# A change to a kernel

A Trainium2 kernel in raw Bass. Each change is traced through the code before it is run; then its result is given, and at the end why.

## The inputs

From the reference program:

~~~python
D_MODEL = 2048
BATCH = 1
SEQ = 512
DEPTH = 1
DEC_BATCH = 8
DEC_SEQ = 1
PAST_LEN = 1024
PAGE_SIZE = 128
MIX_WIDTH = D_MODEL
HEAD_DIM = 128
SB_HEADS = (MIX_WIDTH // 2) // HEAD_DIM
CM_DIM = 128
CM_HEADS = (MIX_WIDTH - SB_HEADS * HEAD_DIM) // CM_DIM
SB_W = SB_HEADS * HEAD_DIM
CM_W = CM_HEADS * CM_DIM
IN_W = 3 * SB_W + 2 * CM_W
CHUNK = 128
Q_BLOCK = 128
D_FF = ((8 * D_MODEL // 3 + 255) // 256) * 256
PLE_DIM = 256
EPS = 1e-6
SB_SCALE = 1.0 / math.sqrt(HEAD_DIM)
SB_BIAS_MIN = 2.0
SB_BIAS_MAX = 8.0
kernel_name = "hymba_stickbreak_chunkmlp_decode_step"
_drawn_inputs = setup_inputs
def setup_inputs(seed: int = 0) -> dict:
    key = jax.random.key(seed)
    ks = jax.random.split(key, 32)
    n_pages = PAST_LEN // PAGE_SIZE
    n_used = DEC_BATCH * n_pages
    n_phys = n_used + max(1, n_used // 4)
    def nrm(k, shape, s):
        return jax.random.normal(k, shape, jnp.float32) * s
    def gain(k, shape):
        return 1.0 + 0.1 * jax.random.normal(k, shape, jnp.float32)
    page_table = jax.random.permutation(ks[4], n_phys)[:n_used].reshape(DEC_BATCH, n_pages).astype(jnp.int32)
    sb_bias = (-jnp.linspace(SB_BIAS_MIN, SB_BIAS_MAX, SB_HEADS, dtype=jnp.float32)[None, :]
               + nrm(ks[25], (DEPTH, SB_HEADS), 0.1))
    return {
        "x_prompt": nrm(ks[0], (BATCH, SEQ, D_MODEL), 1.0),
        "x_sample": nrm(ks[1], (DEC_BATCH, DEC_SEQ, D_MODEL), 1.0),
        "cache_k": nrm(ks[2], (DEPTH, n_phys, PAGE_SIZE, SB_HEADS, HEAD_DIM), 1.0),
        "cache_v": nrm(ks[3], (DEPTH, n_phys, PAGE_SIZE, SB_HEADS, HEAD_DIM), 1.0),
        "page_table": page_table,
        "p_prompt": nrm(ks[5], (DEPTH, BATCH, SEQ, PLE_DIM), 1.0),
        "p_sample": nrm(ks[6], (DEPTH, DEC_BATCH, DEC_SEQ, PLE_DIM), 1.0),
        "g_mix": gain(ks[7], (DEPTH, D_MODEL)),
        "w_in": nrm(ks[8], (DEPTH, D_MODEL, IN_W), D_MODEL ** -0.5),
        "g_q": gain(ks[9], (DEPTH, HEAD_DIM)),
        "g_k": gain(ks[10], (DEPTH, HEAD_DIM)),
        "sb_bias": sb_bias,
        "sgu_ln_g": gain(ks[11], (DEPTH, CM_HEADS, CM_DIM)),
        "sgu_ln_b": nrm(ks[12], (DEPTH, CM_HEADS, CM_DIM), 0.02),
        "w_s": nrm(ks[13], (DEPTH, CM_HEADS, CHUNK, CHUNK), CHUNK ** -0.5),
        "b_s": gain(ks[14], (DEPTH, CM_HEADS, CHUNK)),
        "g_out_sb": gain(ks[15], (DEPTH, SB_W)),
        "g_out_cm": gain(ks[16], (DEPTH, CM_W)),
        "w_out": nrm(ks[17], (DEPTH, MIX_WIDTH, D_MODEL), MIX_WIDTH ** -0.5),
        "g_ffn": gain(ks[18], (DEPTH, D_MODEL)),
        "w_gate": nrm(ks[19], (DEPTH, D_MODEL, D_FF), D_MODEL ** -0.5),
        "w_up": nrm(ks[20], (DEPTH, D_MODEL, D_FF), D_MODEL ** -0.5),
        "w_down": nrm(ks[21], (DEPTH, D_FF, D_MODEL), D_FF ** -0.5),
        "g_ple": gain(ks[22], (DEPTH, D_MODEL)),
        "w_ple_gate": nrm(ks[23], (DEPTH, D_MODEL, D_MODEL), D_MODEL ** -0.5),
        "w_ple_proj": nrm(ks[24], (DEPTH, PLE_DIM, D_MODEL), PLE_DIM ** -0.5),
    }
def setup_inputs(seed=0):
    import zlib
    import numpy as np
    out = dict(_drawn_inputs(seed))
    spreads = {}
    factors = {'sgu_ln_b': 2.908, 'g_ple': 4.359}
    for name, (base, spread) in spreads.items():
        noise = np.random.default_rng([zlib.crc32(name.encode()), seed]).standard_normal(out[name].shape)
        drawn = base * np.exp(spread * noise) if base else spread * noise
        out[name] = __import__('jax').numpy.asarray(drawn.astype(out[name].dtype))
    for name, factor in factors.items():
        out[name] = (out[name] * factor).astype(out[name].dtype)
    return out
~~~

## The kernel

This version passes the check below. Parts that the changes do not touch are left out, as marked.

~~~python
from collections import defaultdict, deque, namedtuple
from contextlib import ExitStack
import concourse.bass as bass
from concourse import mybir
F32 = mybir.dt.float32
F32R = mybir.dt.float32r
I32 = mybir.dt.int32
ALU = mybir.AluOpType
ACT = mybir.ActivationFunctionType
AXIS = mybir.AxisListType
P = 128
D_MODEL = 2048
PROMPT = 512
SAMPLES = 8
TOK = PROMPT + SAMPLES
HALF = TOK // 2
HEADS = 8
# ... lines 18 to 26 left out
U_MLP = HEADS
U_KV = U_MLP + 2 * HEADS
U_OUT = U_KV + 2 * HEADS
U_OUT_SB = U_OUT + 8
U_FFN = U_OUT_SB + 8
# ... lines 32 to 34 left out
U_PROJ = U_LAST_DOWN + FFN_GROUP
# ... lines 36 to 156 left out
    def scalar(u, added, slot, early=False):
# ... lines 158 to 164 left out
    scalar(19, 20, 1, early=True)
# ... lines 166 to 172 left out
    scalar(22, 23, 2, early=True)
# ... lines 174 to 179 left out
    for first, total, free in ((25, 2, 0), (29, 0, 2)):
# ... lines 181 to 192 left out
    scalar(34, 35, 1, early=True)
# ... lines 194 to 229 left out
def v_freed(i):
# ... lines 231 to 238 left out
    return page.add + (0.85 if page.add < U_OUT and (page.add % 2 or page.add < U_KV) else 0.5) + (0.08 if late else 0)
DIAG = lambda kb: slice(kb * P, (kb + 1) * P)
OFF = {0: 512, 1: 1024, 2: 896}
CELLS = 1280
# ... lines 243 to 251 left out
def build(nc, w_units, x_t, p_t, cache_k, cache_v, page_table, g_mix, g_out, g_ffn, g_ple, g_q, g_k,
# ... lines 253 to 257 left out
    with ExitStack() as ctx:
        def sb(name, shape, dt=F32, where=ctx):
            return where.enter_context(nc.sbuf_tensor(name, shape, dt))
        def sem(name):
            return ctx.enter_context(nc.semaphore(name))
        def operand(i, where):
            return [sb(f"op_{half}{i}", [P, GROUPS, HALF], F32R, where=where) for half in ("hi", "lo")]
        with ExitStack() as ffn:
            ops = {i: operand(i, ffn) for i in (0, 1, 2, 5)}
        with ExitStack() as projecting:
# ... lines 268 to 272 left out
        with ExitStack() as ffn:
# ... lines 274 to 279 left out
        with ExitStack() as early:
            k_ring = sb("k_ring", [P, RING, HEADS * P], where=early)
            q_rows = sb("q_rows", [P, HEADS * P], where=early)
            dot_s = sb("dot_s", [P, PAGES * HEADS], where=early)
            acc = sb("acc", [P, HEADS * P], where=early)
            v_ring = sb("v_ring", [P, RING, HEADS * P], where=early)
# ... lines 286 to 292 stand in the diff
            keep_s = sb("keep_s", [P, PAGES * HEADS], where=early)
            chunk_v = sb("chunk_v", [P, HEADS, SAMPLES], where=early)
        with ExitStack() as ffn:
            ops |= {i: operand(i, ffn) for i in (3, 4)}
        h = sb("h", [P, KT, TOK])
        H_KEYS, H_PAGES = 6, 12
        with ExitStack() as first:
            x_sq = sb("x_sq", [P, KT, TOK], where=first)
        with ExitStack() as early:
            q = sb("q", [P, HEADS, TOK], where=early)
            o_cm = sb("o_cm", [P, HEADS, TOK], where=early)
        with ExitStack() as building:
            f = sb("f", [P, KT, TOK], where=building)
        with ExitStack() as ffn:
            ops[6] = operand(6, ffn)
            with ExitStack() as downs:
                t13 = [sb(f"t13_{half}", [P, 2, 2, HALF], F32R, where=downs) for half in ("hi", "lo")]
                t24 = [sb(f"t24_{half}", [P, 2, 2, HALF], F32R, where=downs) for half in ("hi", "lo")]
# ... lines 311 to 317 stand in the diff
        gain_ffn = sb("gain_ffn", [P, KT])
        gain_ple = sb("gain_ple", [P, KT])
        table = sb("table", [1, N_PAGES], I32)
        with ExitStack() as mixer:
            sq = sb("sq", [P, TOK], where=mixer)
# ... lines 323 to 329 stand in the diff
            gain_q = sb("gain_q", [P, 1], where=mixer)
            gain_k = sb("gain_k", [P, 1], where=mixer)
            lng = sb("lng", [P, HEADS], where=mixer)
            lnb = sb("lnb", [P, HEADS], where=mixer)
            bias = sb("bias", [P, HEADS], where=mixer)
            w00 = sb("w00", [P, HEADS], where=mixer)
            dot_pad = sb("dot_pad", [P, 1], where=mixer)
            a_s = sb("a_s", [P, 3, PAGES * HEADS], where=mixer)
            y = sb("y", [P, 2, TOK], where=mixer)
            v_tok = sb("v_tok", [P, 4, P], where=mixer)
            with ExitStack() as mlp:
                vg = sb("vg", [P, TOK], where=mlp)
                ug = sb("ug", [P, TOK], where=mlp)
                w_mix = sb("w_mix", [P, HEADS, P], where=mlp)
# ... lines 344 to 350 stand in the diff
            part = sb("part", [P, 4, HALF], where=ffn)
            b2 = [sb(f"b2_{half}", [P, 2, 2, HALF], F32R, where=ffn) for half in ("hi", "lo")]
            b11 = [sb(f"b11_{half}", [P, 2, HALF], F32R, where=ffn) for half in ("hi", "lo")]
        with ExitStack() as late:
# ... lines 355 to 357 left out
            with ExitStack() as proj_in:
# ... lines 359 to 363 left out
        out_ps = ctx.enter_context(nc.psum_tensor("out_ps", [P, 4, 512], F32))
        pair_ps = ctx.enter_context(nc.psum_tensor("pair_ps", [P, 2, 512], F32))
        tok_mix = ctx.enter_context(nc.psum_tensor("tok_mix", [P, 2, 512], F32))
        tok_ps, mix_ps = tok_mix[:, 0, :], tok_mix[:, 1, :]
# ... lines 368 to 412 left out
        DOWN_BANKS = (bank_x, bank_z, bank_v, bank_x, bank_z, bank_y, bank_v)
# ... lines 414 to 417 left out
        pair_flat = pair_ps[:, :, :].rearrange("p a n -> p (a n)")
# ... lines 419 to 472 left out
        tok_read = sem("tok_read")
        mix_read = sem("mix_read")
        pair_read = sem("pair_read")
        r_done = sem("r_done")
# ... lines 477 to 483 stand in the diff
        masked = sem("masked")
        vec_step = sem("vec_step")
        p_lo_done = sem("p_lo_done")
        op_built = sem("op_built")
# ... lines 488 to 519 left out
        later_ready = sem("later_ready")
# ... lines 521 to 523 left out
        for u in range(U_OUT + 2):
            if u - 1 in SUM_END:
                tok_jobs.append(("later", u - 1))
            if U_MLP + 2 <= u <= U_KV and u % 2 == 0 or U_KV + 2 <= u <= U_OUT and u % 2 == 0:
                tok_jobs.append(("turn", u))
            if U_KV + 3 <= u <= U_OUT + 1 and u % 2 == 1:
# ... lines 530 to 535 left out
        def _(sp):
            def load_unit(u):
                if u >= 2:
                    sp.wait_ge(lo_done, 2 * u - 2)
                src = w_units[u] if u < U_FFN else w_units[U_PROJ + u - U_FFN]
                sp.dma_start(w_raw[:, u % 2, :], src).then_inc(w_in[u % 2], 16)
# ... lines 542 to 570 left out
            for dst, src in ((gain_out[:, :], g_out), (gain_ffn[:, :], g_ffn),
# ... lines 572 to 576 left out
                sp.dma_start(dst, src).then_inc(consts_in, 16)
# ... lines 578 to 580 left out
            for u in range(U_FFN):
# ... lines 582 to 591 left out
                if U_KV + 2 <= u <= U_OUT and u % 2 == 0:
# ... lines 593 to 595 left out
                    sp.wait_ge(out_read, U_KV + 2 * i + 2)
# ... lines 597 to 675 left out
        def _(pool):
            steps = [0]
            def chained(ins):
                steps[0] += 1
                ins.then_inc(pool_step, 1)
                pool.wait_ge(pool_step, steps[0])
            pool.memset(ones[:, :], 1.0).then_inc(ones_built, 1)
            pool.wait_ge(ones_built, 1)
# ... lines 684 to 690 stand in the diff
            chained(pool.affine_select(out=ident[:, :], in_=ones[:, :], compare_op=ALU.is_equal,
                                       fill=0.0, base=0, pattern=[[-1, P]], channel_multiplier=1))
            pool.memset(one[:, :], 1.0).then_inc(built, 1)
            pool.wait_ge(consts_in, CONSTS * 16)
            pool.affine_select(out=w_mix[:, :, :], in_=w_mix[:, :, :], compare_op=ALU.is_ge, fill=0.0,
                               base=0, pattern=[[0, HEADS], [1, P]], channel_multiplier=-1)\
                .then_inc(built, 1)
            def load_v(j):
                page = pool.value_load(table[0:1, j:j + 1], min_val=0, max_val=N_PHYS - 1)
                before, slot_of_v = v_before(j), V_PLAN[j].slot
                if before is None:
# ... lines 702 to 714 left out
            def add_squares(x, total, cols, done=pool_step):
                chained(pool.tensor_tensor(pool_sq[:, cols], x, x, ALU.mult))
                ins = pool.tensor_tensor(total[:, cols], total[:, cols], pool_sq[:, cols], ALU.add)
                if done is pool_step:
# ... lines 719 to 722 left out
            jobs = [(U_OUT + 0.45 if v_before(j) is None else v_freed(v_before(j)), "load", j)
                    for j in range(V_SLOTS, N_PAGES)]
            jobs += [(U_MLP + 3.5 + 2 * i, "mlp", i) for i in range(HEADS)]
            jobs += [(U_KV + 3.97 + 2 * i, "attention", i) for i in range(HEADS - 1)]
# ... lines 727 to 732 left out
            for _, kind, i in sorted(jobs):
# ... lines 734 to 738 left out
                else:
                    pool.wait_ge(tok_read, reads_before("av", U_KV + 3 + 2 * i) + 1)
# ... lines 741 to 749 left out
            pool.tensor_tensor(sb_r[:, PROMPT:TOK], sb_r[:, PROMPT:TOK], y[:, 0, 0:n], ALU.add).then_inc(sb_sum_done, 1)
# ... lines 751 to 790 left out
            for row, half in ((1, 1), (0, 1), (1, 0)):
                pool.dma_start(quarter(row, half), sums_of(q_dram), accum_op=ALU.add).then_inc(merged, 16)
# ... lines 793 to 795 left out
        def _(act):
# ... lines 797 to 799 left out
            def chained(ins):
                steps[0] += 1
                ins.then_inc(act_step, 1)
                act.wait_ge(act_step, steps[0])
            def high_w(u, j):
                cols = slice(j * 8 * P, (j + 1) * 8 * P)
                act.activation(w_hi[:, u % 2, cols], w_raw[:, u % 2, cols], ACT.Copy).then_inc(hi_done, 1)
# ... lines 807 to 812 left out
            def split(dst, src, gain):
                act.activation(dst, src, ACT.Copy, scale=gain).then_inc(x_hi_done, 1)
# ... lines 815 to 826 left out
            def square_head(n, src):
                if n:
                    act.wait_ge(norm_done, n)
                act.activation(sq[:, :], src, ACT.Square).then_inc(sq_done, 1)
            def logits(i):
# ... lines 832 to 834 left out
                chained(act.activation(z[:, 0:1024], pair_flat, ACT.Identity, bias=bias[:, i:i + 1],
                                       scale=SCALE))
                act.activation(z[:, 1024:CELLS], mix_ps[:, 0:CELLS - 1024], ACT.Identity,
                               bias=bias[:, i:i + 1], scale=SCALE).then_inc(z_done, 1)
            def take_turned(u):
# ... lines 840 to 845 stand in the diff
            def soften(jobs):
                for l, zz, _ in jobs:
                    chained(act.activation(l, zz, ACT.Abs))
                for l, _, _ in jobs:
# ... lines 850 to 860 left out
            def weigh_pages(u, n=None):
                pages = [j for j, page in enumerate(V_PLAN) if page.by == "scalar" and page.weigh == u]
                for j in pages if n is None else pages[n:n + 1]:
# ... lines 864 to 866 left out
                    for hd in range(HEADS):
                        values = v_slot(j)[:, hd * P:(hd + 1) * P]
                        at = pg * HEADS + hd
                        ins = act.activation(values, values, ACT.Copy, scale=a_s[:, b % 3, at:at + 1])
# ... lines 871 to 879 left out
            def weigh_residual(k):
# ... lines 881 to 884 left out
                act.activation(f[:, k, :], h[:, k, :], ACT.Copy, scale=gain_ffn[:, k:k + 1]).then_inc(f_done, 1)
# ... lines 886 to 912 left out
            for u in range(1, U_FFN):
# ... lines 914 to 934 left out
                elif u <= U_KV:
# ... lines 936 to 947 left out
                    if u == U_KV:
                        load_ln_exp()
                elif u < U_OUT and u % 2 == 1:
                    i = (u - U_KV - 1) // 2
# ... lines 952 to 966 left out
                elif u <= U_OUT:
                    i = (u - U_KV - 2) // 2
# ... lines 969 to 975 left out
                    soften([(soft[:, :], z[:, :], soft_done)] + sample_job(u))
                    if i:
                        act.wait_ge(av_ready, i)
                    else:
# ... lines 980 to 985 stand in the diff
                    act.activation(z[:, :], z[:, :], ACT.Exp).then_inc(a_done, 1)
                else:
                    split_w(u + 1)
                if u == U_OUT + 3:
# ... lines 990 to 995 stand in the diff
                        if k >= 2:
                            weigh_residual(k - 2)
                if u == U_OUT_SB + 2:
                    act.wait_ge(p_in, 16)
                    act.wait_ge(v_out, 16 * HEADS)
                    for k in range(2):
                        act.activation(p_hi[:, k, :], p_raw[:, k, :], ACT.Copy).then_inc(p_hi_done, 1)
# ... lines 1003 to 1013 left out
            def take_proj(n):
# ... lines 1015 to 1017 left out
                act.activation(halves(proj_stage[:, n % STAGES, :]), tile_ps(n), ACT.Copy).then_inc(proj_taken, 1)
            def high_op(i, g, src, built_at):
                act.wait_ge(op_built, built_at + g + 1)
                act.activation(ops[i][0][:, 4 * g:4 * g + 4, :], src, ACT.Copy).then_inc(op_hi_done, 1)
            def after_end(end):
                act.wait_ge(ended, end)
            def high(job, dst, src):
                act.wait_ge(ended, FREED[job])
                act.activation(dst, src, ACT.Copy).then_inc(hi_done, 1)
# ... lines 1027 to 1057 left out
            def copy_part(n, acc):
                act.activation(part[:, n, :], acc, ACT.Copy).then_inc(copied, 1)
            def pair_of_tiles(item, acc, begun=False):
# ... lines 1061 to 1063 left out
                if not begun:
# ... lines 1065 to 1074 left out
                    if building:
                        c = (v - 1) % 2
                        act.wait_ge(act_built, 4 * (v - 1) + 2)
                        act.activation(t13[0][:, :, c, :], halves(yg[:, 0, :]), ACT.Copy).then_inc(act_hi_done, 1)
# ... lines 1079 to 1082 left out
                    if building:
                        act.wait_ge(act_built, 4 * (v - 1) + 4)
                        act.activation(t24[0][:, :, c, :], yg[:, :, 0:HALF], ACT.Copy).then_inc(act_hi_done, 1)
# ... lines 1086 to 1097 left out
                if up:
                    act.wait_ge(up_done, v + 1)
                    c = v % 2
                    if v < BUILT_UPS:
                        act.activation(b11[0][:, c, :], yg[:, 0, 0:HALF], ACT.Copy).then_inc(act_hi_done, 1)
                        act.activation(b2[0][:, :, c, :], halves(yg[:, 1, :]), ACT.Copy).then_inc(act_hi_done, 1)
                    else:
                        act.activation(act_hi[:, 2 * c:2 * c + 2, :], yg[:, :, :], ACT.Copy).then_inc(act_hi_done, 1)
                else:
# ... lines 1107 to 1111 left out
                    act.activation(yg[:, 1, HALF:TOK], part[:, 2, :], ACT.Silu, scale=-1.0).then_inc(silu_done, 1)
            def down_tiles(item):
                for k in range(DOWN_JOBS):
                    u, i = k // UNIT_JOBS, DOWN_ORDER[k % UNIT_JOBS]
                    after_end(item.end + k + 1)
                    if i not in (5, 2):
# ... lines 1118 to 1123 left out
                        act.activation(stage(n), DOWN_BANKS[i], ACT.Copy).then_inc(copies_staged, 1)
# ... lines 1125 to 1220 left out
        def _(dve):
            count = {}
            def chained(ins, done=vec_step):
                count[done.name] = count.get(done.name, 0) + 1
                ins.then_inc(done, 1)
                dve.wait_ge(done, count[done.name])
            def low_w(u, j):
                dve.wait_ge(hi_done, 2 * u + j + 1)
                cols = slice(j * 8 * P, (j + 1) * 8 * P)
                dve.tensor_tensor(w_lo[:, u % 2, cols], w_raw[:, u % 2, cols], w_hi[:, u % 2, cols],
                                  ALU.subtract).then_inc(lo_done, 1)
            n_split = [0]
            def low_x(slot, src, gain):
                n_split[0] += 1
                dve.wait_ge(x_hi_done, n_split[0])
                dve.scalar_tensor_tensor(out=x_lo[:, slot, :], in0=src, scalar=gain, in1=x_hi[:, slot, :],
                                         op0=ALU.mult, op1=ALU.subtract).then_inc(x_lo_done, 1)
# ... lines 1238 to 1265 left out
            def keep_sample(b):
# ... lines 1267 to 1269 left out
                chained(dve.scalar_tensor_tensor(out=z_s[:, :], in0=z_s[:, :], scalar=0.0,
                                                 in1=soft_s[:, :], op0=ALU.min, op1=ALU.subtract))
# ... lines 1272 to 1274 left out
                for pg in range(PAGES - 3, -1, -1):
                    chained(dve.tensor_tensor(page(soft_s, pg), page(soft_s, pg + 1), page(keep_s, pg + 1),
                                              ALU.add), keep_s_done if pg == 0 else vec_step)
            def take_values(u):
                for n, (v_u, b) in enumerate(V_UNITS):
                    if v_u == u:
# ... lines 1281 to 1284 left out
                        else:
                            dve.wait_ge(v_read, n)
                            dve.tensor_tensor(sums, sums, o_s_ps(u, b), ALU.add).then_inc(v_read, 1)
            def weigh_page(j):
# ... lines 1289 to 1293 left out
                chained(dve.tensor_tensor(values, values, weights, ALU.mult), v_weighed)
            def add_page(j):
# ... lines 1296 to 1298 left out
                chained(dve.tensor_tensor(total, total, v_slot(j), ALU.add), v_added)
            def pages_of(u, early=False):
                for j, page in enumerate(V_PLAN):
                    if page.by == "vector" and page.weigh == u and not early:
                        weigh_page(j)
                    if page.add == u and page.early == early and not is_first(j):
                        add_page(j)
            def weigh_sample(b):
                dve.wait_ge(later_s_ready, b + 1)
                count[tok_read.name] = reads_before("later", SUM_END[b])
                chained(dve.tensor_tensor(z_s[:, :], z_s[:, :], tok_ps[:, 0:PAGES * HEADS], ALU.subtract),
                        tok_read)
                chained(dve.tensor_copy(dot_pad[:, :], z_s[:, 0:1]), arg_s_done)
            def diagonal(x):
                return x[:, 0:PROMPT].rearrange("p (c n) -> p c n", c=4)
            causal4 = causal[:, :].unsqueeze(1).to_broadcast([P, 4, P])
            def keep_head(i):
                dve.wait_ge(soft_done, i + 1)
                chained(dve.scalar_tensor_tensor(out=keep[:, :], in0=z[:, :], scalar=0.0, in1=soft[:, :],
# ... lines 1318 to 1328 stand in the diff
                chained(dve.tensor_tensor(z[:, 1024:CELLS], z[:, 1024:CELLS], mix_ps[:, 0:CELLS - 1024],
                                          ALU.subtract), arg_done)
            def mask_weights(i):
                dve.wait_ge(a_done, i + 1)
                chained(dve.tensor_tensor(diagonal(z), diagonal(z), causal4, ALU.mult), masked)
            def out_tile(n, r):
# ... lines 1335 to 1338 left out
                chained(dve.tensor_tensor(h[:, m, :], h[:, m, :], sq[:, :], ALU.add),
                        h_final if n >= KT else vec_step)
            dve.wait_ge(gain_in, 16)
            for k in range(KT):
                low_x(k, h[:, k, :], gain_mix[:, k:k + 1])
                if k == 0:
                    dve.wait_ge(first_hi_done, 1)
                    dve.tensor_tensor(w_lo[:, 0, 0:FIRST_COLS], w_raw[:, 0, 0:FIRST_COLS], w_hi[:, 0, 0:FIRST_COLS],
                                      ALU.subtract).then_inc(first_lo_done, 1)
                if k == 1:
                    dve.wait_ge(hi_done, 1)
                    dve.tensor_tensor(w_lo[:, 0, FIRST_COLS:8 * P], w_raw[:, 0, FIRST_COLS:8 * P],
                                      w_hi[:, 0, FIRST_COLS:8 * P], ALU.subtract).then_inc(lo_done, 1)
# ... lines 1352 to 1355 left out
            for k in range(2, KT, 2):
                dve.wait_ge(sq_done, k + 2)
                chained(dve.tensor_tensor(x_sq[:, 0:2, :], x_sq[:, 0:2, :], x_sq[:, k:k + 2, :], ALU.add))
            chained(dve.tensor_tensor(x_r[:, :], x_sq[:, 0, :], x_sq[:, 1, :], ALU.add), sum_done)
# ... lines 1360 to 1363 left out
            for u in range(1, U_FFN):
# ... lines 1365 to 1369 left out
                def score_next(early=False):
                    if pages and not (early and pages[0] % PAGES in (0, PAGES - 1)):
                        score_page(pages.pop(0))
                take_values(u - 1)
                if u <= U_OUT:
                    if t > U_KV and t % 2 == 1 and t > U_KV + 2:
                        dve.wait_ge(v_out, 16 * ((t - U_KV - 1) // 2))
# ... lines 1377 to 1421 left out
                elif u <= U_OUT and u % 2 == 0:
                    i = (u - U_KV - 2) // 2
# ... lines 1424 to 1443 left out
                if U_KV < u < U_OUT and u % 2 == 1:
                    i = (u - U_KV - 1) // 2
                    if u > U_KV + 1:
                        low_w(u + 1, 0)
                        low_w(u + 1, 1)
                    pages_of(u, early=True)
# ... lines 1450 to 1462 left out
                if u in SB_SPLITS:
                    for k in SB_SPLITS[u]:
                        low_x(k, q[:, k, :], gain_out[:, k:k + 1])
                if u in SUM_END and u <= U_KV:
# ... lines 1467 to 1472 stand in the diff
                    for k in range(2):
                        dve.wait_ge(p_hi_done, k + 1)
# ... lines 1475 to 1480 stand in the diff
            def low(job, src):
                dve.wait_ge(hi_done, JOB0 + job + 1)
                dve.tensor_tensor(slot(w_lo, job), src, slot(w_hi, job), ALU.subtract).then_inc(lo_done, 1)
            def low_blocks(job, src):
                dve.wait_ge(hi_done, JOB0 + job + 1)
                dve.tensor_tensor(as_blocks(slot(w_lo, job)), src, as_blocks(slot(w_hi, job)), ALU.subtract)\
# ... lines 1487 to 1489 left out
            def add_weights(dst, x, w, op=ALU.add):
                dve.tensor_tensor(dst, x, w, op).then_inc(w_summed, 1)
            def low_pair(item, k):
                src = {0: raw(item.loads), 3: raw(item.loads + 3), 4: raw(item.loads + 1),
                       6: raw(item.loads + 2)}
                low(item.jobs + k, src[k] if k in src else w_sum[:, :])
# ... lines 1496 to 1504 left out
            def down_sums(item, u, n):
                h0, total = item.loads + 2 * u, as_blocks(down_sum(u))
                if n == 0:
# ... lines 1508 to 1512 left out
                    add_weights(blocks_of(h0 + 1, 0), blocks_of(h0, 0), blocks_of(h0 + 1, 0), ALU.subtract)
                elif n == 1:
                    after_low(item.jobs + UNIT_JOBS * u + 2)
                    add_weights(total, total, blocks_of(h0, 0), ALU.subtract)
                else:
                    after_low(item.jobs + UNIT_JOBS * u + 4)
                    add_weights(total, blocks_of(h0, 1), total, ALU.subtract)
# ... lines 1520 to 1556 left out
            def join(dst, x, w):
                dve.tensor_tensor(dst, x, w, ALU.add).then_inc(joined, 1)
            def pair_of_tiles(item, after, acc, begun=False):
# ... lines 1560 to 1565 left out
                if building:
                    dve.wait_ge(act_hi_done, his + 1)
                    dve.tensor_tensor(b11[1][:, c, :], y11, b11[0][:, c, :], ALU.subtract).then_inc(act_lo_done, 1)
                    dve.wait_ge(act_lo_done, lows + 1)
                    dve.tensor_tensor(y11, y12, y11, ALU.subtract).then_inc(act_built, 1)
                    dve.wait_ge(act_built, built + 1)
                    dve.tensor_tensor(y12, y22, y12, ALU.subtract).then_inc(act_built, 1)
# ... lines 1573 to 1575 left out
                if not begun:
                    low_pair(item, 3)
                    last_sum(item)
                    if building:
# ... lines 1580 to 1583 left out
                        dve.tensor_tensor(y11, y22, y11, ALU.subtract).then_inc(act_built, 1)
                        dve.wait_ge(act_built, built + 3)
                        dve.tensor_tensor(y21, y21, y11, ALU.subtract).then_inc(act_built, 1)
# ... lines 1587 to 1608 left out
                if up:
                    dve.wait_ge(ended, item.end + 7)
                    dve.scalar_tensor_tensor(out=y21, in0=x_acc, scalar=-1.0, in1=y21,
                                             op0=ALU.mult, op1=ALU.mult).then_inc(up_read, 1)
                    dve.scalar_tensor_tensor(out=y22, in0=part[:, 2, :], scalar=-1.0, in1=y22,
                                             op0=ALU.mult, op1=ALU.mult).then_inc(up_done, 1)
                begin(after, 3)
                if up and v >= BUILT_UPS:
                    n = v % 2
                    dve.wait_ge(act_hi_done, 4 * BUILT_UPS + v - BUILT_UPS + 1)
                    dve.tensor_tensor(act_lo[:, 2 * n:2 * n + 2, :], yg[:, :, :], act_hi[:, 2 * n:2 * n + 2, :],
                                      ALU.subtract).then_inc(act_lo_done, 1)
            def add_outputs(item, u, n):
# ... lines 1622 to 1624 left out
                dve.tensor_tensor(stage(k), stage(k), (bank_y, bank_v)[n], ALU.add).then_inc(sums_staged, 1)
# ... lines 1626 to 1647 left out
            def scale_op(half_k, half_t, g):
                x = quad(half_k, half_t, g)
                r = h_r[:, half_t * HALF:(half_t + 1) * HALF].unsqueeze(1).to_broadcast([P, 4, HALF])
                dve.tensor_tensor(x, x, r, ALU.mult).then_inc(op_built, 1)
# ... lines 1652 to 1719 left out
            for j in range(2 * FFN_GROUP):
                for k in range(2 * j, 2 * j + 2):
# ... lines 1722 to 1724 left out
                    dve.tensor_tensor(halves(h[:, k, :]), halves(h[:, k, :]), last_ps(k), ALU.add).then_inc(taken, 1)
# ... lines 1726 to 1730 left out
            for m in range(KT - 1):
# ... lines 1732 to 1734 left out
                dve.tensor_tensor(halves(y_gate[:, :]), tile_ps(m), halves(h_r[:, :]), ALU.mult).then_inc(taken, 1)
# ... lines 1736 to 1739 left out
            for a in range(2):
                half = slice(a * HALF, (a + 1) * HALF)
                dve.wait_ge(ended, GATE.end + KT + a)
                dve.tensor_tensor(y_gate[:, half], tile_ps(KT - 1)[:, a, :], h_r[:, half], ALU.mult).then_inc(taken, 1)
# ... lines 1744 to 1747 left out
        def _(pe):
            def block_products(u, blk, t, hi, lo, first, last):
                cols = slice(blk * P, (blk + 1) * P)
                terms = ((w_hi, hi), (w_hi, lo), (w_lo, hi))
                for n, (w, x) in enumerate(terms):
                    for a in range(2):
                        mm = pe.matmul(out_ps[:, 2 * (t % 2) + a, 0:HALF], w[:, u % 2, cols],
                                       x[:, a * HALF:(a + 1) * HALF],
                                       start=first and n == 0, stop=last and n == len(terms) - 1)
                if last:
                    mm.then_inc(out_done, 1)
# ... lines 1759 to 1780 left out
            def sum_features(x, ready, done, reader):
                pe.wait_ge(ready, done)
                wait_free(pair_free, reader)
                for a in range(2):
                    mm = pe.matmul(pair_ps[:, a, 0:HALF], ones[:, :], x[:, a * HALF:(a + 1) * HALF],
                                   start=True, stop=True)
                return mm
            def sum_head(n):
                sum_features(sq, sq_done, X_SQUARES + n + 1, (ln_done, n + 1)).then_inc(ms_ready, 1)
            def turn(src, u, ready, done):
                pe.wait_ge(ready, done)
                pe.wait_ge(tok_read, reads_before("turn", u))
                for c in range(4):
                    mm = pe.transpose(tok_ps[:, c * P:(c + 1) * P], src[:, c * P:(c + 1) * P], ident[:, :])
                mm.then_inc(turned, 1)
            def mix(i):
# ... lines 1797 to 1799 left out
                for c in range(4):
                    mm = pe.matmul(mix_ps[:, c * P:(c + 1) * P], v_tok[:, c, :], w_mix[:, i, :],
                                   start=True, stop=True)
                mm.then_inc(mixed, 1)
            def scores(i):
# ... lines 1805 to 1807 left out
                for kb in range(4):
                    key = k_head[:, kb * P:(kb + 1) * P]
                    mm = pe.matmul(pair_flat[:, DIAG(kb)], key, q[:, i, kb * P:(kb + 1) * P],
                                   start=True, stop=True)
                for kb in range(3):
                    n = (3 - kb) * P
                    key = k_head[:, kb * P:(kb + 1) * P]
                    dst = mix_ps[:, 0:n] if kb == 1 else pair_flat[:, OFF[kb]:OFF[kb] + n]
# ... lines 1816 to 1837 stand in the diff
                for kb in range(4):
                    pe.matmul(tok_ps[:, DIAG(kb)], v_tok[:, kb, :], z[:, DIAG(kb)], start=kb == 0,
                              stop=False, skip_group_check=True)
                for kb in range(3):
                    n = (3 - kb) * P
                    mm = pe.matmul(tok_ps[:, PROMPT - n:PROMPT], v_tok[:, kb, :], z[:, OFF[kb]:OFF[kb] + n],
                                   start=False, stop=kb == 2, skip_group_check=True)
                mm.then_inc(av_ready, 1)
# ... lines 1846 to 1849 left out
            def weigh_values(j, u):
# ... lines 1851 to 1857 left out
                for hd in range(HEADS):
                    at = pg * HEADS + hd
                    mm = pe.matmul(o_s_ps(u, b)[:, hd:hd + 1], v_slot(j)[:, hd * P:(hd + 1) * P],
                                   a_s[:, b % 3, at:at + 1], start=False, stop=j == pages[-1],
                                   skip_group_check=True)
                mm.then_inc(v_used, 1)
            def sum_total(u, b):
# ... lines 1865 to 1867 left out
                for hd in range(HEADS):
                    mm = pe.matmul(o_s_ps(u, b)[:, hd:hd + 1], v_slot(first)[:, hd * P:(hd + 1) * P], ones[:, 0:1],
                                   start=False, stop=True, skip_group_check=True)
                mm.then_inc(total_used, 1)
            def sum_later_sample(b, u):
                pe.wait_ge(keep_s_done, b + 1)
                pe.wait_ge(tok_read, reads_before("later", u))
                n = (PAGES - 1) * HEADS
                pe.matmul(tok_ps[:, 0:PAGES * HEADS], later[:, :], keep_s[:, :], start=True, stop=False,
                          skip_group_check=True)
                pe.matmul(tok_ps[:, 0:n], ones[:, :], soft_s[:, 0:n], start=False, stop=True,
                          skip_group_check=True).then_inc(later_s_ready, 1)
# ... lines 1880 to 1883 left out
            for u in range(1, U_FFN):
# ... lines 1885 to 1928 left out
                elif u == U_MLP:
                    pe.wait_ge(norm_done, HEADS)
                    wait_free(pair_free, (pair_read, 1))
                    for hd in range(HEADS):
                        mm = pe.transpose(pair_flat[0:SAMPLES, hd * P:(hd + 1) * P], q[:, hd, PROMPT:TOK],
                                          ident[:, :])
                    mm.then_inc(q_rows_ready, 1)
# ... lines 1936 to 1945 left out
            def plain_block(job, b, tile, hi, lo, first, last):
                cols = slice(b * P, (b + 1) * P)
                w_h, w_l = slot(w_hi, job)[:, cols], slot(w_lo, job)[:, cols]
                for n, (w, x) in enumerate(((w_h, hi), (w_h, lo), (w_l, hi))):
                    for a in range(2):
                        mm = pe.matmul(tile[:, a, :], w, x[:, a * HALF:(a + 1) * HALF],
                                       start=first and n == 0, stop=last and n == 2)
                if last:
                    mm.then_inc(ended, 1)
            def product(item, k, acc, fresh):
# ... lines 1956 to 1958 left out
                for g in range(GROUPS):
# ... lines 1960 to 1963 left out
                    for n, (w, x) in enumerate(((w_h, hi), (w_h, lo), (w_l, hi))):
                        mm = pe.matmul(acc, w, x[:, g, :], start=fresh and g == 0 and n == 0,
                                       stop=g == GROUPS - 1 and n == 2, skip_group_check=True)
                mm.then_inc(ended, 1)
# ... lines 1968 to 1997 left out
            def down_tiles(item):
                pair0 = 4 * (item.n + 1)
                pe.wait_ge(act_lo_done, lows_of_up(2 * (item.n + 1)))
                for k in range(DOWN_JOBS):
# ... lines 2002 to 2025 left out
                    for a in range(2):
                        for c in range(2):
# ... lines 2028 to 2030 left out
                            for n, (w, x) in enumerate(((w_h, hi), (w_h, lo), (w_l, hi))):
                                mm = pe.matmul(DOWN_BANKS[i][:, a, :], w, x, start=fresh and c == 0 and n == 0,
                                               stop=c == 1 and n == 2, skip_group_check=True)
                    mm.then_inc(ended, 1)
            def sum_residual():
# ... lines 2036 to 2041 left out
                for a in range(2):
                    mm = pe.matmul(pair_ps[:, a, 0:HALF], ones[:, :], f[:, KT - 1, a * HALF:(a + 1) * HALF],
                                   start=False, stop=True)
                mm.then_inc(x_sum_ready, 1)
# ... lines 2046 to 2103 left out
            for a in range(2):
                for b in range(SLOTS):
# ... lines 2106 to 2110 left out
                    for n, (w, x) in enumerate(((w_h, x_hi), (w_h, x_lo), (w_l, x_hi))):
                        mm = pe.matmul(tile_ps(KT - 1)[:, a, :], w, x[:, k, half], start=b == 0 and n == 0,
                                       stop=b == SLOTS - 1 and n == 2)
                mm.then_inc(ended, 1)
# ... lines 2115 to 2183 left out
~~~

## The check

Each version is built for the chip and then run in the instruction-level simulator with its race detector on. The run must end, and the outputs must be finite and agree with the reference within bounds. A version can fail by a data race, a semaphore race, a deadlock, NaN or inf, wrong values, a read of memory that it has not written, or a refusal by the build. The simulator fills memory that was never written with NaN and refuses most reads of bytes that still belong to an earlier tile.

## Change 1, to the kernel above

~~~diff
--- before.py
+++ after.py
@@ -286,7 +286,9 @@
             sb("pad", [P, 32], where=early)
             with ExitStack() as before_keep:
                 k_third = sb("k_third", [P, HEADS * P], where=before_keep)
-            keep = sb("keep", [P, CELLS], where=early)
+            with ExitStack() as plain_keep:
+                keep = sb("keep", [P, CELLS], where=plain_keep)
+            keep_lo = sb("keep_lo", [P, CELLS], F32R, where=early)
             pool_sq = sb("pool_sq", [P, TOK], where=early)
             z_s = sb("z_s", [P, PAGES * HEADS], where=early)
             soft_s = sb("soft_s", [P, PAGES * HEADS], where=early)
@@ -311,7 +313,9 @@
             act_hi = sb("act_hi", [P, FFN_GROUP, TOK], F32R, where=ffn)
             act_lo = sb("act_lo", [P, FFN_GROUP, TOK], F32R, where=ffn)
         proj = sb("proj", [P, KT, TOK])
-        ones = sb("ones", [P, P])
+        with ExitStack() as as_f32:
+            ones = sb("ones", [P, P], where=as_f32)
+        ones_r = sb("ones_r", [P, P], F32R)
         eps = sb("eps", [P, 1])
         one = sb("one", [P, 1])
         gain_out = sb("gain_out", [P, KT])
@@ -323,7 +327,9 @@
             sb_r = sb("sb_r", [P, TOK], where=mixer)
             cm_r = sb("cm_r", [P, TOK], where=mixer)
             x_r = sb("x_r", [P, TOK], where=mixer)
-            later = sb("later", [P, P], where=mixer)
+            with ExitStack() as as_f32:
+                later = sb("later", [P, P], where=as_f32)
+            later_r = sb("later_r", [P, P], F32R, where=mixer)
             causal = sb("causal", [P, P], where=mixer)
             ident = sb("ident", [P, P], where=mixer)
             gain_mix = sb("gain_mix", [P, KT], where=mixer)
@@ -344,7 +350,9 @@
                 b_mix = sb("b_mix", [P, HEADS, P], where=mlp)
             k_head = sb("k_head", [P, TOK], where=mixer)
             z = sb("z", [P, CELLS], where=mixer)
-            soft = sb("soft", [P, CELLS], where=mixer)
+            with ExitStack() as softening:
+                soft = sb("soft", [P, CELLS], where=softening)
+            keep_hi = sb("keep_hi", [P, CELLS], F32R, where=mixer)
         with ExitStack() as ffn:
             staging = sb("staging", [P, STAGES, TOK], where=ffn)
             yg = sb("yg", [P, 2, TOK], where=ffn)
@@ -477,7 +485,9 @@
         cm_done = sem("cm_done")
         k_used = sem("k_used")
         z_s_done = sem("z_s_done")
-        keep_done = sem("keep_done")
+        keep_masked = sem("keep_masked")
+        keep_hi_done = sem("keep_hi_done")
+        keep_lo_done = sem("keep_lo_done")
         keep_s_done = sem("keep_s_done")
         arg_done = sem("arg_done")
         arg_s_done = sem("arg_s_done")
@@ -684,7 +694,7 @@
             chained(pool.memset(eps[:, :], EPS))
             chained(pool.memset(cm_r[:, :], 0.0))
             chained(pool.memset(sb_r[:, :], 0.0))
-            chained(pool.affine_select(out=later[:, :], in_=ones[:, :], compare_op=ALU.is_gt, fill=0.0,
+            chained(pool.affine_select(out=later_r[:, :], in_=ones[:, :], compare_op=ALU.is_gt, fill=0.0,
                                        base=0, pattern=[[-1, P]], channel_multiplier=1))
             chained(pool.affine_select(out=causal[:, :], in_=ones[:, :], compare_op=ALU.is_gt, fill=0.0,
                                        base=0, pattern=[[1, P]], channel_multiplier=-1))
@@ -840,6 +850,9 @@
                 act.wait_ge(turned, turns.index(u) + 1)
                 act.activation(v_tok[:, :, :].rearrange("p c n -> p (c n)"), tok_ps[:, :], ACT.Copy)\
                     .then_inc(tok_read, 1)
+            def high_keep(i):
+                act.wait_ge(keep_masked, i + 1)
+                act.activation(keep_hi[:, :], keep[:, :], ACT.Copy).then_inc(keep_hi_done, 1)
             def take_attention(i):
                 act.wait_ge(av_ready, i + 1)
                 act.activation(q[:, i, 0:PROMPT], tok_ps[:, :], ACT.Copy).then_inc(tok_read, 1)
@@ -980,6 +993,8 @@
                         act.wait_ge(mixed, HEADS)
                     take_turned(u)
                     weigh_pages(u)
+                    if u < U_OUT:
+                        high_keep(i)
                 elif u == U_OUT + 2:
                     split_w(u + 1)
                     act.wait_ge(arg_done, HEADS)
@@ -990,6 +1005,8 @@
                     take_attention(HEADS - 1)
                 if u > U_OUT:
                     weigh_pages(u)
+                if u == U_OUT + 1:
+                    high_keep(HEADS - 1)
                 if u > U_OUT_SB:
                     for k in range(2 * (u - U_OUT_SB - 1), 2 * (u - U_OUT_SB)):
                         square_residual(k)
@@ -1318,11 +1335,10 @@
                                                  op0=ALU.max, op1=ALU.add))
                 chained(dve.scalar_tensor_tensor(out=z[:, :], in0=z[:, :], scalar=0.0, in1=soft[:, :],
                                                  op0=ALU.min, op1=ALU.subtract))
-                chained(dve.tensor_tensor(diagonal(keep), diagonal(keep), causal4, ALU.mult))
-                chained(dve.tensor_tensor(soft[:, 0:P], keep[:, DIAG(3)], keep[:, 896:1024], ALU.add))
-                chained(dve.tensor_tensor(soft[:, P:2 * P], keep[:, DIAG(2)], keep[:, 1024:1152], ALU.add))
-                chained(dve.tensor_tensor(soft[:, 2 * P:3 * P], soft[:, 0:P], keep[:, 1152:1280], ALU.add),
-                        keep_done)
+                chained(dve.tensor_tensor(diagonal(keep), diagonal(keep), causal4, ALU.mult), keep_masked)
+            def low_keep(i):
+                dve.wait_ge(keep_hi_done, i + 1)
+                chained(dve.tensor_tensor(keep_lo[:, :], keep[:, :], keep_hi[:, :], ALU.subtract), keep_lo_done)
             def exponents(i):
                 dve.wait_ge(later_ready, i + 1)
                 chained(dve.tensor_tensor(z[:, 0:1024], z[:, 0:1024], pair_flat, ALU.subtract), pair_read)
@@ -1467,6 +1483,8 @@
                     keep_sample(SUM_END.index(u))
                 while pages:
                     score_next()
+                if U_KV < u < U_OUT and u % 2 == 0:
+                    low_keep((u - U_KV - 2) // 2)
                 if u % 2 or u <= U_KV or u >= U_OUT:
                     pages_of(u)
                 if u == U_OUT_SB + 2:
@@ -1475,6 +1493,8 @@
                         dve.tensor_tensor(p_lo[:, k, :], p_raw[:, k, :], p_hi[:, k, :], ALU.subtract)\
                             .then_inc(p_lo_done, 1)
                 if u >= U_OUT:
+                    if u == U_OUT + 1:
+                        low_keep(HEADS - 1)
                     out_tile(2 * (u - U_OUT), cm_r if u < U_OUT_SB else sb_r)
             low_w(U_FFN + 1, 0)
             out_tile(2 * KT - 1, sb_r)
@@ -1816,22 +1836,33 @@
                     mm = pe.matmul(dst, key, q[:, i, PROMPT - n:PROMPT], start=True, stop=True)
                 mm.then_inc(z_ready, 1)
             def sum_later(i):
-                pe.wait_ge(keep_done, i + 1)
                 wait_free(pair_free, (pair_read, i + 2))
                 wait_free(mix_free, (arg_done, i + 1))
-                pe.matmul(pair_flat[:, 0:512], later[:, :], keep[:, 0:512], start=True, stop=True)
-                pe.matmul(pair_flat[:, 512:1024], later[:, :], keep[:, 512:1024], start=True, stop=False,
-                          skip_group_check=True)
-                for col, src in ((512, keep[:, DIAG(1)]), (640, soft[:, P:2 * P]),
-                                 (768, soft[:, 2 * P:3 * P]), (896, keep[:, DIAG(3)])):
-                    pe.matmul(pair_flat[:, col:col + P], ones[:, :], src, start=False, stop=col == 896,
+                for part in (keep_hi, keep_lo):
+                    first, last = part is keep_hi, part is keep_lo
+                    if first:
+                        pe.wait_ge(keep_hi_done, i + 1)
+                    else:
+                        pe.wait_ge(keep_lo_done, i + 1)
+                    pe.matmul(pair_flat[:, 0:512], later_r[:, :], part[:, 0:512], start=first, stop=last,
                               skip_group_check=True)
-                pe.matmul(mix_ps[:, 0:256], later[:, :], keep[:, 1024:CELLS], start=True, stop=False,
-                          skip_group_check=True)
-                pe.matmul(mix_ps[:, 0:P], ones[:, :], keep[:, DIAG(2)], start=False, stop=False,
-                          skip_group_check=True)
-                pe.matmul(mix_ps[:, P:2 * P], ones[:, :], soft[:, 0:P], start=False, stop=True,
-                          skip_group_check=True).then_inc(later_ready, 1)
+                    pe.matmul(pair_flat[:, 512:1024], later_r[:, :], part[:, 512:1024], start=first, stop=False,
+                              skip_group_check=True)
+                    pe.matmul(mix_ps[:, 0:256], later_r[:, :], part[:, 1024:CELLS], start=first, stop=False,
+                              skip_group_check=True)
+                    pe.matmul(pair_flat[:, 512:896], ones_r[:, :], part[:, 128:512], start=False, stop=False,
+                              skip_group_check=True)
+                    pe.matmul(pair_flat[:, 896:1024], ones_r[:, :], part[:, DIAG(3)], start=False, stop=False,
+                              skip_group_check=True)
+                    pe.matmul(pair_flat[:, 640:896], ones_r[:, :], part[:, 1024:CELLS], start=False, stop=False,
+                              skip_group_check=True)
+                    pe.matmul(pair_flat[:, 768:896], ones_r[:, :], part[:, 896:1024], start=False, stop=last,
+                              skip_group_check=True)
+                    pe.matmul(mix_ps[:, 0:256], ones_r[:, :], part[:, 256:512], start=False, stop=False,
+                              skip_group_check=True)
+                    mm = pe.matmul(mix_ps[:, P:2 * P], ones_r[:, :], part[:, 896:1024], start=False, stop=last,
+                                   skip_group_check=True)
+                mm.then_inc(later_ready, 1)
             def attend(i, u):
                 pe.wait_ge(masked, i + 1)
                 pe.wait_ge(tok_read, reads_before("av", u))
~~~

### Trace

**Step 1. The hunks in order.**
- `keep` moves into its own closed scope. `keep_lo` ([P, 1280], F32R) follows in `early`, at the address `keep` gave back.
- `ones` gets a closed scope and `ones_r` (F32R) follows. `later`/`later_r` and `soft`/`keep_hi` are arranged the same way.
- Semaphore `keep_done` is replaced by `keep_masked`, `keep_hi_done` and `keep_lo_done`.
- GpSimd's `affine_select` now writes `later_r`.
- ScalarE gains `high_keep(i)`, called on even u below U_OUT, and for head 7 at U_OUT+1.
- VectorE loses three adds into `soft` and gains `low_keep(i)`, called on even u below U_OUT, and for head 7 at U_OUT+1.
- TensorE `sum_later` becomes nine matmuls for the high part and nine for the low part, into both `pair_flat` banks and the `mix_ps` bank.

**Step 2. Space.** Each pair has equal shape and 4-byte elements. `keep_lo` takes 1280 × 4 = 5120 bytes where `keep` took 5120. `keep_hi` over `soft` is also 5120, and the [P, P] pairs are 512 each. The closed scopes return the first tensor's bytes, so growth is zero and every pair shares one address.

**Step 3. Who writes `later_r` and `ones_r`?** `affine_select(out=later_r...)` writes the triangle. `sum_later_sample` still reads those bytes as `later`, with fp32 `keep_s`. The values are 0 and 1, exact under either dtype.

`ones_r` has no writer under that name. Its bytes come from `pool.memset(ones[:, :], 1.0).then_inc(ones_built, 1)`, followed by `pool.wait_ge(ones_built, 1)`. They are therefore written and hold 1.0, so a reader by address gets neither NaN nor another tensor's value; nothing printed writes the `ones` bytes afterwards.

Could the build refuse an F32R operand whose only producer is an fp32 memset under another name? The Trainium skill does not say, and no printed line shows such a check. This stays open as a risk, not a finding.

**Step 4. Operand legality.** `high_keep` is an ACT Copy from F32 SBUF to F32R SBUF, the same kind of instruction as the one filling `w_hi`. `low_keep` subtracts F32R from F32 into F32R, as `low_w` does. Both new matmul operands are F32R. The widths are 128, 256, 384 and 512, at most one bank. The destination 512:1024 of `pair_flat` is exactly the second bank, and 0:512 the first. No output crosses a bank.

**Step 5. Does the new sum cover the old terms?** Old column 512 took `keep[:, DIAG(1)]`, that is 128:256. Column 640 took DIAG(2) + 1024:1152. Column 768 took DIAG(3) + 896:1024 + 1152:1280. Column 896 took DIAG(3). Mix 0:128 took DIAG(2), and mix 128:256 took DIAG(3) + 896:1024.

In the new code, 512:896 receives 128:512, giving DIAG(1), DIAG(2) and DIAG(3) to 512, 640 and 768. Then 640:896 receives 1024:1280, giving 1024:1152 to 640 and 1152:1280 to 768. Next 768:896 receives 896:1024, and 896:1024 receives DIAG(3). Mix 0:256 receives 256:512, which is DIAG(2) then DIAG(3), and mix P:2P receives 896:1024. Every old term appears once, and the `later` products cover the same columns.

**Step 6. PSUM bits.** In the high pass, `start=first` is true on one matmul per bank: 0:512, 512:1024 and mix 0:256. Each is the first in its bank and covers every column later added to. On the Trainium skill's PSUM page, such a start clears the bank's bits and overwrites, and later matmuls without it add where the bit is set. The low pass has `start=False` throughout, so it adds. The three groups interleave but lie in three banks, so no start clears another's bits. `stop` has no effect on the data.

**Step 7. Precision.** `keep_hi + keep_lo` rebuilds `keep` up to the rounding of the residual, and both are multiplied by exact 0s and 1s. The three-term weight products already rely on the same split. No wrong values arise here.

**Step 8. In-place subtract.** `low_keep` writes `keep_lo`, the bytes of its own `in0=keep`. Addresses match element for element, so each element is read before it is replaced. ScalarE also reads `keep`, in `high_keep(i)`; `dve.wait_ge(keep_hi_done, i + 1)` holds the write until that has completed.

**Step 9. `keep_hi` over `soft`, head 0.** VectorE reads `soft` in the `op0=ALU.max` and `op0=ALU.min` instructions. Both are `chained`, so each has completed before the masking multiply is issued. That multiply increments `keep_masked` to 1, and ScalarE waits for 1 before writing `keep_hi`. The removed adds and the removed `sum_later` matmuls that read `soft` were its only later uses for this head. The write is ordered.

**Step 10. Reuse by the next head.** `soften` for head 1 overwrites `keep_hi`. ScalarE needs `sum_later(0)` finished first. `arg_done` 1 comes from `exponents(0)`, which waits `later_ready` 1; that increment sits on the last low matmul, and the skill has matmuls complete in program order. Does ScalarE wait `arg_done` before `soften` of head 1? The wait for Exp is visible only for head 7 (`act.wait_ge(arg_done, HEADS)`); lines 952 to 966 are left out. `logits(1)` overwrites `z`, which Exp of head 0 must already have turned into weights. Further, `soften` of head 1 produces `soft` only after that. For `keep`, VectorE itself passes `exponents(0)` before `keep_head(1)`. No unordered pair is shown.

**Step 11. Counts and last trip.** With U_OUT − U_KV = 16, even u from U_KV+2 to U_OUT−2 gives i = 0 to 6. Head 7, at u = U_OUT, is excluded by `u < U_OUT` and done at U_OUT+1 on both engines. That makes eight increments of each semaphore, matching waits 1 to 8. Each has a single producer, so no semaphore race appears.

**Step 12. Can the new waits close a cycle?** `high_keep(i)` follows `take_turned(u)` and so needs TensorE's `turn`. If `sum_later(i)` stood before that `turn` on TensorE, or `exponents(7)` before `low_keep(7)` on VectorE, a deadlock would follow. Those calls are left out. Visible: ScalarE asks for `arg_done` 8 only at U_OUT+2, after `high_keep(7)` at U_OUT+1. That fits the last `sum_later` falling late enough. `low_keep(7)` waits only on that ScalarE copy, and ScalarE's `high_keep(7)` waits only on masking at U_OUT+1. No cycle is visible in the printed lines.

**Step 13. Weighing.** Values, PSUM grouping and printed orderings hold. The riskiest new access is TensorE reading `ones_r`, filled under the name `ones`; `pool.memset(ones[:, :], 1.0)` on the same bytes closes the unwritten-memory question. A refusal over its dtype and a cycle through left-out calls are the remaining doubts. The forecast is a pass with moderate confidence.

Verdict before the run: it passes the check (chance of passing: 66 in 100).

### Result

The version read memory that it had not written, or went out of bounds.

~~~text
RuntimeError: Attempt to read data for sbuf tensor later (id: 69) accessed memory that's potentially conflicting with
  - later_r (line 260, 
~~~

## Trying a fix

The message, cut after `later_r (line 260, `, refuses a read through `later` (id 69) because those bytes belong to `later_r`. The change redirects `affine_select` to `out=later_r[:, :]`, but `sum_later_sample` still passes `later[:, :]` to its fp32 matmul. After the first scope closes, the two equal-sized tensors share an address yet remain different tiles; equal bytes do not transfer ownership. The reverse slip stands beside it: the memset writes `ones`, while `sum_later` reads never-written `ones_r`. Each constant can have one allocation, with both dtypes as views of it, and an F32R producer. Second allocations would cost 512 bytes per partition each, in a likely tight space. The memset therefore fills `ident` first, and `affine_select` makes `ones_r` from it. The `keep` and `soft` pairs are fully rewritten before each change of reader.

~~~diff
--- before.py
+++ after.py
@@ -314,7 +314,6 @@
             act_lo = sb("act_lo", [P, FFN_GROUP, TOK], F32R, where=ffn)
         proj = sb("proj", [P, KT, TOK])
-        with ExitStack() as as_f32:
-            ones = sb("ones", [P, P], where=as_f32)
         ones_r = sb("ones_r", [P, P], F32R)
+        ones = ones_r[:, :].bitcast(F32)
         eps = sb("eps", [P, 1])
         one = sb("one", [P, 1])
@@ -328,7 +327,6 @@
             cm_r = sb("cm_r", [P, TOK], where=mixer)
             x_r = sb("x_r", [P, TOK], where=mixer)
-            with ExitStack() as as_f32:
-                later = sb("later", [P, P], where=as_f32)
             later_r = sb("later_r", [P, P], F32R, where=mixer)
+            later = later_r[:, :].bitcast(F32)
             causal = sb("causal", [P, P], where=mixer)
             ident = sb("ident", [P, P], where=mixer)
@@ -690,5 +688,7 @@
                 ins.then_inc(pool_step, 1)
                 pool.wait_ge(pool_step, steps[0])
-            pool.memset(ones[:, :], 1.0).then_inc(ones_built, 1)
+            chained(pool.memset(ident[:, :], 1.0))
+            pool.affine_select(out=ones_r[:, :], in_=ident[:, :], compare_op=ALU.is_ge, fill=1.0,
+                               base=0, pattern=[[0, P]], channel_multiplier=0).then_inc(ones_built, 1)
             pool.wait_ge(ones_built, 1)
             chained(pool.memset(eps[:, :], EPS))
~~~

Fp32 and F32R readers now name the tensor that was written, so neither constant can meet a foreign tile, and no space is added. `ones_built` still rises once, after the ones are complete; `ident` is overwritten only after that wait. One more `pool_step` is counted by `chained`, but a left-out absolute wait on it could be upset. The remaining risks are the view call's acceptance by the build and a cycle or race through left-out calls. A pass is more likely than not. Chance of passing: 68 in 100.

The patched version passed the check.

The pass confirms that one tensor per constant, read through views, ends the refusal; the patched version was not run on a chip. The same bytes still hold the same 0s and 1s, so the patch only quiets the check, at the cost of an extra Pool instruction before `ones_built`. "an F32R producer" as a need is unproven. The tight space was a guess at left-out lines.

## Why change 1 failed

The rule comes from the check's text and the message: for most reads, a read through one tensor must not touch bytes that another tensor was the last to write. The message names only `later`; that `ones_r` would be refused as well is inferred from the same rule, and no run showed it. Before the change, `later` and `ones` were each written and read under one name. Pairs such as `keep`/`keep_lo` are refilled under the name that is read, which is why the patched version can keep them.

Only the checker objects. By the code, both names mean the same address, and the stored values 0 and 1 are the ones wanted. The repair changes ownership and leaves the values alone. Chip behaviour was not run.

The trace in hindsight. Step 3 went wrong. It found both facts, "`sum_later_sample` still reads those bytes as `later`" and "`ones_r` has no writer under that name", then argued from addresses: "a reader by address gets neither NaN nor another tensor's value". It assumed that the simulator tracks bytes and not owners. The check already said that it "refuses most reads of bytes that still belong to an earlier tile". Comparing `out=later_r[:, :]` with the operand `later[:, :]` would have shown it.

Step 13 repeated the error by closing `ones_r` with a memset made under the name `ones`. Step 3's other worry, a refusal of an F32R operand filled by an fp32 memset, is left untested by the patched version, which fills `ones_r` with an F32R `affine_select`.

Step 10 rests partly on left-out lines, namely the ScalarE wait before Exp of heads 0 to 6 and the order of the VectorE calls. The patched version met no fault there. The term count in step 5 and the eight increments in step 11 recount correctly.

To carry over. When a change gives a second tensor the bytes of a closed scope, check for every read that the last writer of those bytes used the same tensor. Equal address and equal values do not satisfy this simulator, while a bitcast view of one tensor did.
